# A change to a kernel

A Trainium2 kernel in Tile. Each change is traced through the code before it is run; then its result is given, and at the end why.

## The inputs

From the reference program:

~~~python
D_MODEL = 4096
BATCH = 1
SEQ = 256
DEPTH = 1
MIX_WIDTH = D_MODEL
CONV_WIDTH_CH = MIX_WIDTH // 2
ATTN_HEADS = 16
HEAD_DIM = 128
ATTN_WIDTH = ATTN_HEADS * HEAD_DIM
CONV_KERNEL = 31
DILATED_PATTERNS = ((128, 1), (512, 4), (2048, 16))
ATTN_BLOCK = 128
REL_BUCKETS = 32
REL_MAX_DISTANCE = 1024
NORM_EPS = 1e-6
LN_EPS = 1e-5
NEG_INF = -1e30
IN_SPLITS = (CONV_WIDTH_CH, CONV_WIDTH_CH, CONV_WIDTH_CH,
             ATTN_WIDTH, ATTN_WIDTH, ATTN_WIDTH, ATTN_WIDTH)
IN_WIDTH = sum(IN_SPLITS)
kernel_name = "hybrid_conformer_conv_dilated_window_attn_encoder"
_drawn_inputs = setup_inputs
def setup_inputs(seed: int = 0) -> dict:
    key = jax.random.key(seed)
    ks = jax.random.split(key, 12)
    f32 = jnp.float32
    x = jax.random.normal(ks[0], (BATCH, SEQ, D_MODEL), f32)
    norm_g = 1.0 + 0.02 * jax.random.normal(ks[1], (DEPTH, D_MODEL), f32)
    w_in = jax.random.normal(ks[2], (DEPTH, D_MODEL, IN_WIDTH), f32) * D_MODEL ** -0.5
    q_norm_g = 1.0 + 0.02 * jax.random.normal(ks[3], (DEPTH, HEAD_DIM), f32)
    k_norm_g = 1.0 + 0.02 * jax.random.normal(ks[4], (DEPTH, HEAD_DIM), f32)
    rel_bias = 0.5 * jax.random.normal(ks[5], (REL_BUCKETS, ATTN_HEADS), f32)
    conv_w = jax.random.normal(ks[6], (DEPTH, CONV_KERNEL, CONV_WIDTH_CH), f32) * CONV_KERNEL ** -0.5
    conv_b = 0.02 * jax.random.normal(ks[7], (DEPTH, CONV_WIDTH_CH), f32)
    conv_ln_g = 1.0 + 0.02 * jax.random.normal(ks[8], (DEPTH, CONV_WIDTH_CH), f32)
    conv_ln_b = 0.02 * jax.random.normal(ks[9], (DEPTH, CONV_WIDTH_CH), f32)
    w_out = jax.random.normal(ks[10], (DEPTH, MIX_WIDTH, D_MODEL), f32) * MIX_WIDTH ** -0.5
    return {"x": x, "norm_g": norm_g, "w_in": w_in, "q_norm_g": q_norm_g, "k_norm_g": k_norm_g,
            "rel_bias": rel_bias, "conv_w": conv_w, "conv_b": conv_b, "conv_ln_g": conv_ln_g,
            "conv_ln_b": conv_ln_b, "w_out": w_out}
def setup_inputs(seed=0):
    import zlib
    import numpy as np
    out = dict(_drawn_inputs(seed))
    spreads = {}
    factors = {'norm_g': 7.086,
     'q_norm_g': 8.0,
     'k_norm_g': 8.0,
     'conv_b': 5.978,
     'conv_ln_g': 8.0,
     'conv_ln_b': 8.0}
    for name, (base, spread) in spreads.items():
        noise = np.random.default_rng([zlib.crc32(name.encode()), seed]).standard_normal(out[name].shape)
        drawn = base * np.exp(spread * noise) if base else spread * noise
        out[name] = __import__('jax').numpy.asarray(drawn.astype(out[name].dtype))
    for name, factor in factors.items():
        out[name] = (out[name] * factor).astype(out[name].dtype)
    return out
~~~

## The kernel

This version passes the check below.

~~~python
import math
from collections import deque
from contextlib import ExitStack
import numpy as np
import concourse.bass as bass
import concourse.tile as tile
from concourse import mybir
from concourse._compat import with_exitstack
F32 = mybir.dt.float32
F32R = mybir.dt.float32r
AF = mybir.ActivationFunctionType
ALU = mybir.AluOpType
AX = mybir.AxisListType
P = 128
S = 256
D = 4096
KT = D // P
NH = 16
DH = 128
CW = 2048
TAPS = 31
MID = TAPS // 2
NORM_EPS = 1e-6
LN_EPS = 1e-5
SCALE = DH ** -0.5
NEG = -1e30
RB = 32
NDEL = 2 * S
DVE_STEP, ACT_STEP = 950, 1400
AHEAD = 3
RAW = 3
XN_LOAD = {1 + (5 * c + 1) // 2: c for c in range(8)}
XN_SQUARE = {n + 5 + s: (c, s) for n, c in XN_LOAD.items() for s in range(2)}
EVAC_TABLE = {"conv": AF.Sigmoid, "agv": AF.Silu, "gate": AF.Silu}
C_VAL, C_GLU, C_GATE, C_Q, C_K, C_V, C_AG = (2048 * i for i in range(7))
GROUPS = [("conv", cb, C_GLU + 512 * cb, C_VAL + 512 * cb) for cb in range(4)]
for _hg in range(4):
    GROUPS.append(("agv", _hg, C_AG + 512 * _hg, C_V + 512 * _hg))
    GROUPS.append(("qk", _hg, C_Q + 512 * _hg, C_K + 512 * _hg))
GROUPS += [("gate", gp, C_GATE + 1024 * gp, C_GATE + 1024 * gp + 512) for gp in range(2)]
N_IN = len(GROUPS)
GROUPS += [("out", og, 1024 * og, 1024 * og + 512) for og in range(4)]
FUSED = (0, 1, 2, 3, 4, 5)
OUT_ORDERS = [(8, 9, 10, 0, 6, 1, 11, 2, 7, 3, 12, 4, 13, 5, 14, 15)]
OUT_ORDERS += 3 * [(8, 9, 0, 10, 1, 11, 2, 6, 3, 7, 4, 12, 5, 13, 14, 15)]
W_SLOTS, W_MORE = 8, 2
VECS = {"conv_b": 0, "ln_g": 16, "ln_b": 32, "q_g": 48, "k_g": 49}
def _relative():
    bucket, pattern = np.zeros(NDEL, np.int64), np.zeros(NDEL, np.float32)
    half, exact, dmax = RB // 2, RB // 4, 1024
    for m in range(NDEL):
        d = m - (S - 1)
        n = abs(d)
        if n < exact:
            b = n
        else:
            b = exact + int(
                np.float32(np.log(np.float32(n) / np.float32(exact)))
                / np.float32(math.log(dmax / exact))
                * np.float32(half - exact)
            )
            b = min(b, half - 1)
        b += half if d > 0 else 0
        bucket[m] = b
        c = int(n <= 64) + int(n % 4 == 0 and n <= 256) + int(n % 16 == 0 and n <= 1024)
        pattern[m] = math.log(c) if c else NEG
    return bucket, pattern
class Lane:
    def __init__(self, width):
        self.gens = deque()
        self.width = width
    def add(self, gen):
        self.gens.append(gen)
    def step(self, left):
        spent = 0
        for gen in list(self.gens)[: self.width]:
            if min(left) <= 0:
                break
            try:
                cost = next(gen) or 0
            except StopIteration:
                self.gens.remove(gen)
                continue
            cost = cost if isinstance(cost, tuple) else (cost, 0)
            for i in range(2):
                left[i] -= cost[i]
            spent += sum(cost)
        return spent
@with_exitstack
def layer_kernel(
    ctx: ExitStack,
    tc: tile.TileContext,
    x,
    x_cols,
    w,
    vecs,
    conv_w,
    bias_rows,
    y,
):
    nc = tc.nc
    xs = x[0].rearrange("(s p) d -> p s d", p=P)
    const = ctx.enter_context(tc.tile_pool(name="const", bufs=1))
    sb = ctx.enter_context(tc.tile_pool(name="sb", bufs=1))
    ps = ctx.enter_context(tc.tile_pool(name="ps", bufs=1, space=bass.MemoryType.PSUM))
    def t4(name):
        return sb.tile([P, 4, 256], F32, tag="c4", bufs=15, name=name)
    def t2(name):
        return sb.tile([P, 512], F32, tag="t2", bufs=6, name=name)
    def h2(name):
        return t2(name).rearrange("p (a b) -> p a b", a=2)
    def side(name):
        return ps.tile([P, 512], F32, tag="side", bufs=4, name=name)
    ones = const.tile([P, P], F32, name="ones")
    nc.vector.memset(ones, 1.0 / CW)
    def rsqrt(src, shape, mul, eps, name):
        n = int(np.prod(shape[1:]))
        tag = "rs_small" if n <= 32 else "rs_big"
        v = sb.tile(shape, F32, tag=tag, bufs=6, name=name + "v")
        r = sb.tile(shape, F32, tag=tag, bufs=6, name=name + "r")
        t = sb.tile(shape, F32, tag=tag, bufs=6, name=name + "t")
        cost = 60 + n
        nc.vector.tensor_scalar(v, src, mul, eps, op0=ALU.mult, op1=ALU.add)
        yield cost
        nc.scalar.activation(r, v, AF.Sqrt)
        yield
        nc.vector.reciprocal(r, r)
        nc.vector.tensor_mul(t, r, r)
        yield 3 * cost
        nc.vector.tensor_mul(t, t, v)
        nc.vector.tensor_scalar(t, t, -0.5, 1.5, op0=ALU.mult, op1=ALU.add)
        nc.vector.tensor_mul(r, r, t)
        yield 3 * cost
        return r
    warm = const.tile([P, 1], F32, name="warm")
    first_x = const.tile([P, KT + S], F32, name="first_x")
    g_cols = first_x[:, 0:KT]
    vec_cols = const.tile([P, 50], F32, name="vec_cols")
    def col(nm, i=0):
        return vec_cols[:, VECS[nm] + i : VECS[nm] + i + 1]
    n_pairs = KT // 2
    groups, n_in = GROUPS, N_IN
    NG = len(groups)
    raw_tiles = {}
    def load_pair(j, cuts=(0, 2048), between=None):
        g, jj = divmod(j, n_pairs)
        if g >= NG:
            return
        if groups[g][0] == "out":
            jj = (OUT_ORDERS[g - n_in][jj] + n_pairs // 2) % n_pairs
        rt = sb.tile([P, 2048], F32, tag="raw", bufs=RAW, name=f"raw{j}")
        raw_tiles[j] = rt.rearrange("p (k c) -> p k c", k=2)
        for lo, hi in zip(cuts, cuts[1:]):
            nc.sync.dma_start(rt[:, lo:hi], w[g, jj, :, lo:hi])
            if between and hi == 1024:
                between()
    w_split = {}
    def ws(name):
        return sb.tile([P, 1024], F32R, tag="ws", bufs=W_SLOTS, name=name)
    def split_w(n):
        j, kk = divmod(n, 2)
        src = raw_tiles[j][:, kk]
        wh, wl = ws(f"wh{n}"), ws(f"wl{n}")
        if n:
            nc.scalar.copy(wh, src)
            nc.vector.tensor_sub(wl, src, wh.bitcast(F32))
        else:
            a, b = slice(0, 512), slice(512, 1024)
            nc.vector.tensor_copy(wh[:, a], src[:, a])
            split_x(0)
            nc.scalar.copy(wh[:, b], src[:, b])
            for c in (a, b):
                nc.vector.tensor_sub(wl[:, c], src[:, c], wh[:, c].bitcast(F32))
        w_split[n] = (wh, wl)
        if kk == 1:
            del raw_tiles[j]
            load_pair(j + RAW)
    xh, xl = {}, {}
    def new_split(k, nm):
        h = sb.tile([P, S], F32R, tag="xh", bufs=KT, name=f"{nm}h{k}")
        l = sb.tile([P, S], F32R, tag="xl", bufs=KT, name=f"{nm}l{k}")
        return h, l
    ss = const.tile([P, 2, 8], F32, name="ss")
    xT, x_chunks = {}, {}
    def load_xT(k0, n, queue):
        t = t4(f"xT{k0}")
        queue.dma_start(
            t[:, :n, :].rearrange("p a b -> p (a b)"),
            x_cols[:, KT + S * k0 : KT + S * (k0 + n)],
        )
        for i in range(n):
            xT[k0 + i] = t[:, i, :]
    def load_x(c):
        t = t4(f"x{c}").rearrange("p a b -> p (a b)").rearrange("p (s d) -> p s d", s=2)
        nc.sync.dma_start(t, xs[:, :, 512 * c : 512 * c + 512])
        x_chunks[c] = t
    def square_x(c, s):
        junk = t2(f"junk{c}_{s}")
        nc.scalar.activation(
            junk, x_chunks[c][:, s, :], AF.Square, accum_out=ss[:, s, c : c + 1]
        )
    def split_x(k):
        h, l = new_split(k, "x")
        src = xT.pop(k)
        nc.scalar.activation(h, src, AF.Copy, scale=g_cols[:, k : k + 1])
        nc.vector.scalar_tensor_tensor(
            l, src, g_cols[:, k : k + 1], h.bitcast(F32), op0=ALU.mult, op1=ALU.subtract
        )
        xh[k], xl[k] = h, l
    state = {}
    def finish_rstd():
        tot = const.tile([P, 2], F32, name="sstot")
        nc.vector.reduce_sum(tot, ss, axis=AX.X)
        r = yield from rsqrt(tot, [P, 2], 1.0 / D, NORM_EPS, "rx")
        keep = const.tile([P, 2], F32, name="rstd")
        nc.vector.tensor_copy(keep, r)
        state["rstd"] = [keep[:, s : s + 1] for s in range(2)]
    gqk = const.tile([P, 1], F32, name="gqk")
    wT = const.tile([P, 16, TAPS], F32, name="wT")
    bias_dram = tc.dram_tile([NH, NDEL], F32, name="bias_dram")
    def setup_gen():
        for _ in range(8):
            yield
        nc.sync.dma_start(vec_cols, vecs)
        nc.sync.dma_start(wT.rearrange("p a b -> p (a b)"), conv_w)
        for _ in range(4):
            yield
        nc.vector.tensor_mul(gqk, col("q_g"), col("k_g"))
        yield
        tb = t4("tb").rearrange("p a b -> p (a b)")[0:NH, :]
        nc.sync.dma_start(tb, bias_rows)
        for _ in range(4):
            yield
        nc.vector.tensor_add(tb[:, :NDEL], tb[:, :NDEL], tb[:, NDEL:])
        nc.sync.dma_start(bias_dram, tb[:, :NDEL])
        yield 600
    aT, cT, mixA = {}, {}, {}
    conv_ready = {}
    def backwards(ap):
        *lead, (step, n) = ap.ap
        return bass.AP(
            tensor=ap.tensor, offset=ap.offset + (n - 1) * step, ap=[*lead, [-step, n]]
        )
    def turn(tile_, name, flip=False):
        tmp = t4(name)
        src = tile_.rearrange("p a b -> p (a b)")
        flat = tmp.rearrange("p a b -> p (a b)")
        for s in range(2):
            nc.vector.transpose(flat[:, 512 * s : 512 * s + 512], src[:, 512 * s : 512 * s + 512])
            yield 620
        blocks = flat.rearrange("p (s t b x) -> p s t b x", s=2, t=4, b=4)
        dst = src.rearrange("p (t s a x) -> p s t a x", t=4, s=2, a=4)
        for b in range(4):
            for a in range(4):
                v = blocks[32 * a : 32 * a + 32, :, :, b, :]
                to = 3 - a if flip else a
                nc.scalar.copy(
                    dst[32 * b : 32 * b + 32, :, :, to, :], backwards(v) if flip else v
                )
                if a % 2 == 1:
                    yield 0, 620
    def glu_post(cb, a):
        yield
        yield from turn(a, f"turn_a{cb}")
        aT[cb] = a
        conv_ready[cb] = True
    def conv_gen(cb):
        while cb not in conv_ready:
            yield
        a = aT[cb]
        c = cT[cb] = t4(f"cT{cb}")
        for tp in range(0, 4, 2):
            for t in (tp, tp + 1):
                ch = 4 * cb + t
                nc.vector.tensor_scalar(
                    c[:, t, :], a[:, t, :], wT[:, ch, MID : MID + 1], col("conv_b", ch),
                    op0=ALU.mult, op1=ALU.add,
                )
                yield 335
            for k in range(TAPS):
                sh = k - MID
                if sh == 0:
                    continue
                lo, hi = max(0, -sh), min(S, S - sh)
                for t in (tp, tp + 1):
                    ch = 4 * cb + t
                    nc.vector.scalar_tensor_tensor(
                        c[:, t, lo:hi], a[:, t, lo + sh : hi + sh], wT[:, ch, k : k + 1],
                        c[:, t, lo:hi], op0=ALU.mult, op1=ALU.add,
                    )
                    yield 335
    def bcast4(ap):
        return bass.AP(tensor=ap.tensor, offset=ap.offset, ap=[ap.ap[0], [0, 4], [1, S]])
    def channel_mean(srcs, name):
        tot = sb.tile([P, S], F32, tag="rs_big", bufs=6, name=name + "tot")
        for i, make in enumerate(srcs):
            v = make()
            if i:
                part = sb.tile([P, S], F32, tag="rs_big", bufs=6, name=f"{name}p{i}")
            else:
                part = tot
            nc.vector.reduce_sum(part, v.rearrange("p t s -> p s t"), axis=AX.X)
            yield 1135
            if i:
                nc.vector.tensor_add(tot, tot, part)
                yield 335
        yield
        yield
        pm = side(name + "pm")
        nc.tensor.matmul(pm[:, :S], ones, tot, start=True, stop=True)
        yield
        return pm
    conv_done = {}
    def ln_gen():
        pm = yield from channel_mean([lambda cb=cb: cT[cb] for cb in range(4)], "mu")
        mu = sb.tile([P, S], F32, tag="rs_big", bufs=6, name="mu")
        nc.scalar.copy(mu, pm[:, :S])
        yield
        for cb in range(4):
            nc.vector.tensor_sub(cT[cb], cT[cb], bcast4(mu))
            yield 1135
        def square(cb):
            sq = t4(f"sq{cb}")
            nc.scalar.activation(sq, cT[cb], AF.Square)
            return sq
        pv = yield from channel_mean([lambda cb=cb: square(cb) for cb in range(4)], "va")
        r = yield from rsqrt(pv[:, :S], [P, S], 1.0, LN_EPS, "rc")
        for cb in range(4):
            nc.vector.tensor_mul(cT[cb], cT[cb], bcast4(r))
            yield 1135
        for cb in range(4):
            for t in range(4):
                ch = 4 * cb + t
                nc.scalar.activation(
                    cT[cb][:, t, :], cT[cb][:, t, :], AF.Silu,
                    bias=col("ln_b", ch), scale=col("ln_g", ch),
                )
                if t % 2 == 1:
                    yield 900
            conv_done[cb] = True
    mix_ready = {}
    def gate_post(cb, g):
        yield
        yield from turn(g, f"turn_g{cb}")
        while cb not in conv_done:
            yield
        for t in range(4):
            nc.vector.tensor_mul(cT[cb][:, t, :], cT[cb][:, t, :], g[:, t, :])
            mix_ready[NH + 4 * cb + t] = cT[cb][:, t, :]
            yield 335
    def ag_post(hg, ag):
        yield
        yield from turn(ag, f"turn_ag{hg}")
        mixA[hg] = ag
    vt, qt, kt = {}, {}, {}
    qk_ready = {}
    def qk_norm(hg):
        st = sb.tile([P, 16], F32, tag="rs_small", bufs=6, name=f"ssqk{hg}")
        both = (qt[hg], kt[hg])
        for i, src in enumerate(both):
            sq = t4(f"sq{hg}_{i}")
            nc.scalar.activation(sq, src, AF.Square)
            yield 0, 1000
            yield
            for s in range(2):
                o = 8 * i + 4 * s
                v = sq.rearrange("p a b -> p (a b)")[:, 512 * s : 512 * s + 512]
                nc.vector.reduce_sum(
                    st[:, o : o + 4], v.rearrange("p (h d) -> p h d", h=4), axis=AX.X
                )
                yield 600
        r = yield from rsqrt(st, [P, 16], 1.0 / DH, NORM_EPS, f"rqk{hg}")
        for i, src in enumerate(both):
            for s in range(2):
                v = src.rearrange("p a b -> p (a b)")[:, 512 * s : 512 * s + 512]
                v = v.rearrange("p (h d) -> p h d", h=4)
                a = r[:, 8 * i + 4 * s : 8 * i + 4 * s + 4]
                rb = bass.AP(tensor=a.tensor, offset=a.offset, ap=[a.ap[0], [1, 4], [0, DH]])
                nc.vector.tensor_mul(v, v, rb)
                yield 600
        yield from turn(qt[hg], f"turn_q{hg}", flip=True)
        yield from turn(kt[hg], f"turn_k{hg}")
        yield
        nc.vector.tensor_scalar_mul(kt[hg], kt[hg], gqk)
        yield 650
        qk_ready[hg] = True
    def head_gen(hg, hh):
        h = 4 * hg + hh
        hs = slice(DH * hh, DH * hh + DH)
        while hg not in qk_ready:
            yield
        T = sb.tile([P, 384], F32, tag="toep", bufs=2, name=f"T{h}")
        nc.sync.dma_start(
            T,
            bass.AP(
                tensor=bias_dram.tensor,
                offset=bias_dram.offset + h * NDEL,
                ap=[[1, P], [1, 384]],
            ),
        )
        psc = side(f"psc{h}").rearrange("p (i j) -> p i j", i=2)
        for it in range(2):
            nc.tensor.matmul(
                psc[:, it, :], qt[hg][:, hh, P * it : P * it + P], kt[hg][:, hh, :],
                start=True, stop=True,
            )
        yield
        pr = t2(f"pr{h}")
        pi = pr.rearrange("p (i j) -> p i j", i=2)
        window = bass.AP(tensor=T.tensor, offset=T.offset + P, ap=[T.ap[0], [-P, 2], [1, 256]])
        nc.vector.scalar_tensor_tensor(pi, psc, SCALE, window, op0=ALU.mult, op1=ALU.add)
        nm = sb.tile([P, 2], F32, tag="st", bufs=8, name=f"nm{h}")
        z = sb.tile([P, 2], F32, tag="st", bufs=8, name=f"z{h}")
        nc.vector.reduce_max(nm, pi, axis=AX.X, negate=True)
        yield 1200
        for it in range(2):
            nc.scalar.activation(
                pi[:, it, :], pi[:, it, :], AF.Exp,
                bias=nm[:, it : it + 1], accum_out=z[:, it : it + 1],
            )
        yield 0, 700
        nc.vector.reciprocal(z, z)
        for it in range(2):
            nc.vector.tensor_scalar_mul(pi[:, it, :], pi[:, it, :], z[:, it : it + 1])
        yield 600
        tmp = t2(f"turn_p{h}")
        nc.vector.transpose(tmp, pr)
        yield 620
        blocks = tmp.rearrange("p (i j b x) -> p j i b x", i=2, j=2, b=4)
        dst = pr.rearrange("p (j i a x) -> p j i a x", j=2, i=2, a=4)
        for b in range(4):
            for a in range(4):
                nc.scalar.copy(
                    dst[32 * b : 32 * b + 32, :, :, 3 - a, :],
                    backwards(blocks[32 * a : 32 * a + 32, :, :, b, :]),
                )
            yield 0, 800
        yield
        pT = pr.rearrange("p (j i) -> p j i", j=2)
        po = side(f"po{h}")
        for jt in range(2):
            nc.tensor.matmul(
                po[:, :S], vt[hg][:, jt, hs], pT[:, jt, :], start=jt == 0, stop=jt == 1
            )
        yield
        m = mixA[hg][:, hh, :]
        nc.vector.tensor_mul(m, m, po[:, :S])
        mix_ready[h] = m
        yield 400
    mh, ml = {}, {}
    progress = {"in": -1}
    mx = {}
    def mix_split_gen():
        for i in range(KT):
            j, odd = OUT_ORDERS[0][i // 2], i % 2
            kk = 2 * j + odd
            while not (kk in mix_ready and progress["in"] >= i + 2):
                yield
            if j in FUSED:
                if odd:
                    yield from mix_fuse(j)
                continue
            h, l = new_split(kk, "m")
            src = mix_ready[kk]
            nc.scalar.copy(h, src)
            nc.vector.tensor_sub(l, src, h.bitcast(F32))
            mh[kk], ml[kk] = h, l
            yield 335
    def mix_fuse(j):
        a0, a1 = mix_ready[2 * j], mix_ready[2 * j + 1]
        a11, a21, a12, a22 = a0[:, :P], a0[:, P:], a1[:, :P], a1[:, P:]
        sums = t2(f"mix_sums{j}")
        s1, s2, s3, s4 = (sums[:, P * i : P * i + P] for i in range(4))
        nc.vector.tensor_add(s1, a21, a22)
        nc.vector.tensor_sub(s2, s1, a11)
        yield 400
        nc.vector.tensor_sub(s3, a11, a21)
        nc.vector.tensor_sub(s4, a12, s2)
        yield 400
        b0, b1 = new_split(2 * j, "m"), new_split(2 * j + 1, "m")
        more = sb.tile([P, 2, 512], F32R, tag="c4", bufs=15, name=f"mx{j}")
        parts = [[b[:, :P] for b in b0], [b[:, P:] for b in b0], b1]
        parts.append([more[:, i, : 3 * P] for i in range(2)])
        for (h, l), src in zip(parts, (a11, s1, a1, sums[:, P:])):
            nc.scalar.copy(h, src)
            nc.vector.tensor_sub(l, src, h.bitcast(F32))
            yield 300, 300
        names = {"a11": parts[0], "s1": parts[1]}
        names["a12"] = [b[:, :P] for b in b1]
        names["a22"] = [b[:, P:] for b in b1]
        for i in range(3):
            names[f"s{i + 2}"] = [more[:, hl, P * i : P * i + P] for hl in range(2)]
        mx[j] = names
    fg, gate_lane, mix_lane, conv_lane = Lane(3), Lane(1), Lane(1), Lane(1)
    fg.add(setup_gen())
    for cb in range(4):
        conv_lane.add(conv_gen(cb))
    conv_lane.add(ln_gen())
    mix_lane.add(mix_split_gen())
    left = [0, 0]
    def pump():
        for i, quota in enumerate((DVE_STEP, ACT_STEP)):
            left[i] = min(left[i] + quota, quota)
        for _ in range(3):
            mix_lane.step(left)
        gate_lane.step(left)
        fg.step(left)
        for _ in range(8):
            if not conv_lane.step(left):
                break
    xr_tiles = {}
    def add_out(g, e, s, acc, queues=(nc.sync,)):
        c, n = groups[g][2 + e], 512 // len(queues)
        for i, queue in enumerate(queues):
            t = xr_tiles[(g, e)][:, s, n * i : n * i + n]
            nc.vector.tensor_add(t, t, acc[:, n * i : n * i + n])
            queue.dma_start(y[0][P * s : P * s + P, c + n * i : c + n * i + n], t)
    def evacuate(g, e, accs):
        kind, idx = groups[g][:2]
        rstd = state.get("rstd")
        if kind == "conv" and e == 1:
            pair = state["sig"]
        else:
            tile_ = t4(f"{kind}{idx}_{e}")
            pair = tile_.rearrange("p a b -> p (a b)").rearrange("p (s c) -> p s c", s=2)
        for s in range(2):
            t = pair[:, s, :]
            if kind == "conv" and e == 0:
                nc.scalar.activation(t, accs[s], AF.Sigmoid, scale=rstd[s])
                state["sig"], state["sig_tile"] = pair, tile_
            elif kind == "conv":
                nc.vector.scalar_tensor_tensor(t, accs[s], rstd[s], t, op0=ALU.mult, op1=ALU.mult)
            elif kind == "gate" or (kind == "agv" and e == 0):
                nc.scalar.activation(t, accs[s], AF.Silu, scale=rstd[s])
            elif s == 0:
                nc.vector.tensor_scalar_mul(t, accs[s], rstd[s])
            else:
                nc.scalar.activation(t, accs[s], AF.Copy, scale=rstd[s])
        if kind == "conv" and e == 1:
            fg.add(glu_post(idx, state["sig_tile"]))
        elif kind == "gate":
            gate_lane.add(gate_post(2 * idx + e, tile_))
        elif kind == "agv" and e == 0:
            fg.add(ag_post(idx, tile_))
        elif kind == "agv":
            vt[idx] = pair
        elif kind == "qk" and e == 0:
            qt[idx] = tile_
        elif kind == "qk":
            kt[idx] = tile_
            fg.add(qk_norm(idx))
            for hh in range(4):
                fg.add(head_gen(idx, hh))
    accs = {}
    def products(n, e, part):
        g, k = divmod(n, KT)
        if k == 0 and part == 0:
            accs[(g, e)] = [
                ps.tile([P, 512], F32, tag="acc", bufs=4, name=f"acc{g}_{e}_{s}") for s in range(2)
            ]
        h, l = xh[k], xl[k]
        wp = w_split[n][part][:, 512 * e : 512 * e + 512]
        for s in range(2):
            a = accs[(g, e)][s]
            hs, ls = h[:, P * s : P * s + P], l[:, P * s : P * s + P]
            if part == 0:
                nc.tensor.matmul(a, hs, wp, start=k == 0, stop=False)
                nc.tensor.matmul(a, ls, wp, start=False, stop=False)
            else:
                nc.tensor.matmul(a, hs, wp, start=False, stop=k == KT - 1)
        if part == 1:
            if k == KT - 1:
                evacuate(g, e, accs.pop((g, e)))
            if e == 1:
                del w_split[n]
    class Out:
        def __init__(self):
            self.held = {"ws": 0, "c4": 0}
            self.tags = {}
            self.settled = False
            self.parts = {}
            self.todo = deque()
            for u in range((NG - n_in) * n_pairs):
                og, slot = divmod(u, n_pairs)
                j = OUT_ORDERS[og][slot]
                make = self.split_fused if j in FUSED else self.split_plain
                self.todo.extend((n, f, u) for n, f in make(u))
        def tile(self, name, of):
            tag = "ws" if self.held["ws"] < W_SLOTS else "c4"
            self.held[tag] += 1
            self.tags.setdefault(of, []).append(tag)
            bufs = W_SLOTS if tag == "ws" else 15
            return sb.tile([P, 1024], F32R, tag=tag, bufs=bufs, name=name)
        def free(self, of):
            for tag in self.tags.pop(of):
                self.held[tag] -= 1
        def step(self, most=W_SLOTS):
            if not self.todo or sum(self.held.values()) + self.todo[0][0] > most:
                return False
            _, f, u = self.todo.popleft()
            f()
            if not self.todo or self.todo[0][2] != u:
                j = n_in * n_pairs + u
                del raw_tiles[j]
                load_pair(j + RAW)
            return True
        def split_plain(self, u):
            def part(k):
                src = raw_tiles[n_in * n_pairs + u][:, k]
                h, l = self.tile(f"oh{u}_{k}", (u, k)), self.tile(f"ol{u}_{k}", (u, k))
                nc.scalar.copy(h, src)
                nc.vector.tensor_sub(l, src, h.bitcast(F32))
                self.parts[(u, k)] = (h, l)
            return [(2, lambda k=k: part(k)) for k in range(2)]
        def split_fused(self, u):
            kept = {}
            def halves(name, of):
                return self.tile(f"{name}_{u}", (u, of)).rearrange("p (a c) -> p a c", a=2)
            def both(name, src):
                h, l = halves(f"{name}h", name), halves(f"{name}l", name)
                nc.scalar.copy(h, src)
                return h, l
            def low(h, l, src):
                nc.vector.tensor_sub(l, src, h.bitcast(F32))
            def keep(names, h, l):
                for i, nm in enumerate(names):
                    self.parts[(u, nm)] = (h[:, i, :], l[:, i, :])
            def one():
                r = raw_tiles[n_in * n_pairs + u].rearrange("p k (e c) -> p (k e) c", e=2)
                kept["r"] = r
                t13 = kept["t13"] = t4(f"t13_{u}").rearrange("p a b -> p (a b)").rearrange(
                    "p (a c) -> p a c", a=2
                )
                nc.vector.tensor_sub(t13, r[:, 1:4:2, :], r[:, 0:2, :])
                h, l = both("b", r[:, 0:3:2, :])
                low(h, l, r[:, 0:3:2, :])
                keep(("b11", "b21"), h, l)
            def two():
                r, t13 = kept["r"], kept["t13"]
                t24 = kept["t24"] = t4(f"t24_{u}").rearrange("p a b -> p (a b)").rearrange(
                    "p (a c) -> p a c", a=2
                )
                h, l = both("t13", t13)
                nc.vector.tensor_sub(t24[:, 0, :], r[:, 3, :], t13[:, 0, :])
                low(h, l, t13)
                keep(("t1", "t3"), h, l)
            def three():
                r, t24 = kept["r"], kept["t24"]
                nc.vector.tensor_sub(t24[:, 1, :], r[:, 2, :], t24[:, 0, :])
                hl = halves("b22s", "b22")
                nc.scalar.copy(hl[:, 0, :], r[:, 3, :])
                low(hl[:, 0, :], hl[:, 1, :], r[:, 3, :])
                self.parts[(u, "b22")] = (hl[:, 0, :], hl[:, 1, :])
            def four():
                h, l = both("t24", kept["t24"])
                low(h, l, kept["t24"])
                keep(("t2", "t4"), h, l)
            return [(2, one), (2, two), (1, three), (2, four)]
        def bank(self, og, name, tag):
            return ps.tile([P, 512], F32, tag=tag, bufs=4, name=f"{name}_{og}")
        def triple(self, acc, a, b, start, stop):
            nc.tensor.matmul(acc, a[0], b[0], start=start, stop=False)
            nc.tensor.matmul(acc, a[1], b[0], start=False, stop=False)
            nc.tensor.matmul(acc, a[0], b[1], start=False, stop=stop)
        def before(self):
            while self.step(W_SLOTS + (W_MORE if self.settled else 0)):
                pass
        def run(self):
            for og in range(NG - n_in):
                self.group(og)
        def group(self, og):
            tags = ("acc", "side") if og % 2 == 0 else ("side", "acc")
            g = n_in + og
            one = {n: self.bank(og, n, tags[0]) for n in ("c11", "c21", "c12", "c22")}
            more = None
            fused_left = len(FUSED)
            for slot, j in enumerate(OUT_ORDERS[og]):
                u = og * n_pairs + slot
                self.settled |= slot == 10
                if slot == 9:
                    for e in range(2):
                        c = groups[g][2 + e]
                        t = t4(f"xr{g}_{e}").rearrange("p a b -> p (a b)")
                        t = t.rearrange("p (s c) -> p s c", s=2)
                        nc.sync.dma_start(t, xs[:, :, c : c + 512])
                        xr_tiles[(g, e)] = t
                if j in FUSED:
                    if more is None:
                        import sys as _s
                        while j not in mx or fg.gens:
                            _s.stderr.write(f"PUMP og{og} slot{slot} {j in mx} {len(fg.gens)}\n")
                            pump()
                        more = {n: self.bank(og, n, tags[1]) for n in ("m1", "m5", "m6", "m7")}
                    first, last = fused_left == len(FUSED), fused_left == 1
                    self.fused(u, j, one, more, first, last)
                    fused_left -= 1
                    if last:
                        self.add_more(g, more)
                else:
                    self.plain(g, u, j, one, slot == 0, slot == n_pairs - 1)
        def fused(self, u, j, one, more, first, last):
            while j not in mx:
                pump()
            a = mx[j]
            rows = (
                (more["m1"], "a11", "b11", ""), (one["c11"], "a12", "b21", "b"),
                (more["m5"], "s1", "t1", ""), (more["m7"], "s3", "t3", "t13"),
                (one["c12"], "s4", "b22", "b22"),
                (more["m6"], "s2", "t2", ""), (one["c21"], "a22", "t4", "t24"),
            )
            for i, (acc, an, bn, freed) in enumerate(rows):
                self.before()
                own = acc in more.values()
                self.triple(acc, a[an], self.parts.pop((u, bn)), own and first, own and last)
                if freed:
                    self.free((u, freed))
                if i in (2, 5):
                    pump()
        def plain(self, g, u, j, one, first, last):
            for k in (2 * j, 2 * j + 1):
                while k not in mh:
                    pump()
            if last:
                for e in range(2):
                    for s in range(2):
                        for k in range(2):
                            self.before()
                            self.plain_block(u, j, k, s, e, one, False, k == 1)
                        end = g == NG - 1 and (s, e) == (1, 1)
                        add_out(g, e, s, one[f"c{s + 1}{e + 1}"],
                                (nc.scalar, nc.sync) if end else (nc.sync,))
                for k in range(2):
                    del self.parts[(u, k)]
                    self.free((u, k))
                return
            for k in range(2):
                for e in range(2):
                    self.before()
                    for s in range(2):
                        self.plain_block(u, j, k, s, e, one, first and k == 0, False)
                del self.parts[(u, k)]
                self.free((u, k))
                pump()
        def plain_block(self, u, j, k, s, e, one, start, stop):
            h, l = mh[2 * j + k], ml[2 * j + k]
            a = (h[:, P * s : P * s + P], l[:, P * s : P * s + P])
            b = tuple(t[:, 512 * e : 512 * e + 512] for t in self.parts[(u, k)])
            self.triple(one[f"c{s + 1}{e + 1}"], a, b, start, stop)
        def add_more(self, g, more):
            r = [[xr_tiles[(g, e)][:, s, :] for e in range(2)] for s in range(2)]
            m1, u, v = t2(f"m1s{g}"), t2(f"us{g}"), t2(f"vs{g}")
            nc.scalar.copy(m1, more["m1"])
            nc.vector.tensor_add(r[0][1], r[0][1], more["m5"])
            nc.vector.tensor_add(r[1][1], r[1][1], more["m5"])
            nc.vector.tensor_add(u, m1, more["m6"])
            nc.vector.tensor_add(v, u, more["m7"])
            for dst, src in ((r[0][0], m1), (r[0][1], u), (r[1][0], v), (r[1][1], v)):
                nc.vector.tensor_add(dst, dst, src)
    out = Out()
    nc.scalar.dma_start(first_x, x_cols[:, 0 : KT + S])
    xT[0] = first_x[:, KT:]
    load_pair(0, (0, 512, 1024, 2048), between=lambda: load_xT(1, 1, nc.sync))
    load_xT(2, 2, nc.sync)
    load_pair(1, (0, 1024, 2048))
    load_xT(4, 4, nc.sync)
    load_pair(2)
    load_xT(8, 4, nc.sync)
    nc.scalar.copy(warm, ones[:, 0:1])
    spin = side("spin")
    for _ in range(7):
        nc.tensor.matmul(spin[:, :P], ones, ones, start=True, stop=True)
    split_w(0)
    split_x(1)
    split_w(1)
    for n in range(n_in * KT):
        g, k = divmod(n, KT)
        if g == n_in - 1:
            progress["in"] = k
            import sys as _s
            _s.stderr.write(f"k{k} fg{len(fg.gens)} gl{len(gate_lane.gens)} mh{len(mh)} mx{len(mx)} ready{len(mix_ready)}\n")
        if n == 0:
            for part in range(2):
                for e in range(2):
                    products(n, e, part)
            for m in (2, 3):
                split_x(m)
                split_w(m)
            rstd_steps = finish_rstd()
        else:
            products(n, 0, 0)
            if k == KT - 1:
                products(n, 0, 1)
            if k > 0 and n > 1:
                products(n - 1, 1, 0)
                products(n - 1, 1, 1)
            if n + 3 < KT:
                split_x(n + 3)
            if n + AHEAD < n_in * KT:
                split_w(n + AHEAD)
            else:
                out.step()
            if k < KT - 1:
                products(n, 0, 1)
            else:
                products(n, 1, 0)
                products(n, 1, 1)
        if n % 4 == 0 and 12 + n < KT:
            load_xT(12 + n, 4, nc.sync)
        if n in XN_LOAD:
            load_x(XN_LOAD[n])
        if n in XN_SQUARE:
            square_x(*XN_SQUARE[n])
        if k == KT - 3 and groups[g][0] in EVAC_TABLE:
            nc.scalar.activation(warm, ones[:, 0:1], EVAC_TABLE[groups[g][0]])
        if 26 <= n <= 28:
            next(rstd_steps)
        elif n == 29:
            list(rstd_steps)
        pump()
    progress["in"] = KT + 2
    out.run()
def _layout(i):
    def cols(a):
        return a.reshape(-1, P).T
    w_in, w_out = i["w_in"][0], i["w_out"][0]
    n_pairs = KT // 2
    bucket, pattern = _relative()
    w = np.empty((len(GROUPS), n_pairs, P, 2, 2, 512), np.float32)
    for g, (kind, _, *firsts) in enumerate(GROUPS):
        src = w_out if kind == "out" else w_in
        for e, c in enumerate(firsts):
            part = src[:, c : c + 512].reshape(n_pairs, 2, P, 512)
            w[g, :, :, :, e] = part.transpose(0, 2, 1, 3)
    x_cols = i["x"][0].T.reshape(KT, P, S).transpose(1, 0, 2).reshape(P, KT * S)
    vecs = [i[n][0] for n in ("conv_b", "conv_ln_g", "conv_ln_b", "q_norm_g", "k_norm_g")]
    return {
        "x": i["x"],
        "x_cols": np.concatenate([cols(i["norm_g"][0]), x_cols], axis=1),
        "w": w.reshape(len(GROUPS), n_pairs, P, 2048),
        "vecs": np.concatenate([cols(v) for v in vecs], axis=1),
        "conv_w": i["conv_w"][0].T.reshape(16, P, TAPS).transpose(1, 0, 2).reshape(P, -1),
        "bias_rows": np.concatenate(
            [i["rel_bias"].T[:, bucket], np.tile(pattern, (NH, 1))], axis=1
        ),
    }
_OUT = ((1, S, D), "float32")
def kernel(**inputs):
    import concourse.bacc as _bacc
    from concourse.bass_utils import run_bass_kernel_spmd as _run
    nc = _bacc.Bacc("TRN2", target_bir_lowering=False, num_devices=1)
    arrays, args = {}, []
    feed = _layout({name: np.asarray(a) for name, a in inputs.items()})
    for name, a in feed.items():
        a = np.ascontiguousarray(a)
        arrays[f"in_{name}_dram"] = a
        args.append(
            nc.dram_tensor(
                f"in_{name}_dram", a.shape, mybir.dt.from_np(a.dtype), kind="ExternalInput"
            ).ap()
        )
    args.append(
        nc.dram_tensor(
            "out_dram", _OUT[0], mybir.dt.from_np(np.dtype(_OUT[1])), kind="ExternalOutput"
        ).ap()
    )
    with tile.TileContext(nc) as tc, tc.manual_schedule():
        layer_kernel(tc, *args)
    r = _run(nc, [arrays], core_ids=[0])
    return r.results[0]["out_dram"]
~~~

## The check

Each version is built for the chip and then run in the instruction-level simulator with its race detector on. The run must end, and the outputs must be finite and agree with the reference within bounds. A version can fail by a data race, a semaphore race, a deadlock, NaN or inf, wrong values, a read of memory that it has not written, or a refusal by the build. The simulator fills memory that was never written with NaN and refuses most reads of bytes that still belong to an earlier tile. Tile gives a tile its slot at its first write; tiles of one tag take their slots in the order in which the code first writes them, while other ready work may be reordered; a deadlock over slots is found when the kernel is built.

## Change 1, to the kernel above

~~~diff
--- before.py
+++ after.py
@@ -26,7 +26,7 @@
 NEG = -1e30
 RB = 32
 NDEL = 2 * S
-DVE_STEP, ACT_STEP = 950, 1400
+STEP, GATE_STEP = (950, 1400), (1300, 1600)
 AHEAD = 3
 RAW = 3
 XN_LOAD = {1 + (5 * c + 1) // 2: c for c in range(8)}
@@ -257,8 +257,7 @@
                 nc.scalar.copy(
                     dst[32 * b : 32 * b + 32, :, :, to, :], backwards(v) if flip else v
                 )
-                if a % 2 == 1:
-                    yield 0, 620
+            yield 0, 1240
     def glu_post(cb, a):
         yield
         yield from turn(a, f"turn_a{cb}")
@@ -451,21 +450,28 @@
     progress = {"in": -1}
     mx = {}
     def mix_split_gen():
-        for i in range(KT):
-            j, odd = OUT_ORDERS[0][i // 2], i % 2
-            kk = 2 * j + odd
-            while not (kk in mix_ready and progress["in"] >= i + 2):
+        waiting, done = list(OUT_ORDERS[0]), 0
+        while waiting:
+            for j in waiting:
+                if 2 * j in mix_ready and 2 * j + 1 in mix_ready:
+                    break
+            else:
                 yield
+                continue
+            while progress["in"] < done + 3:
+                yield
+            waiting.remove(j)
+            done += 2
             if j in FUSED:
-                if odd:
-                    yield from mix_fuse(j)
+                yield from mix_fuse(j)
                 continue
-            h, l = new_split(kk, "m")
-            src = mix_ready[kk]
-            nc.scalar.copy(h, src)
-            nc.vector.tensor_sub(l, src, h.bitcast(F32))
-            mh[kk], ml[kk] = h, l
-            yield 335
+            for kk in (2 * j, 2 * j + 1):
+                h, l = new_split(kk, "m")
+                src = mix_ready[kk]
+                nc.scalar.copy(h, src)
+                nc.vector.tensor_sub(l, src, h.bitcast(F32))
+                mh[kk], ml[kk] = h, l
+                yield 335
     def mix_fuse(j):
         a0, a1 = mix_ready[2 * j], mix_ready[2 * j + 1]
         a11, a21, a12, a22 = a0[:, :P], a0[:, P:], a1[:, :P], a1[:, P:]
@@ -499,12 +505,12 @@
     mix_lane.add(mix_split_gen())
     left = [0, 0]
     def pump():
-        for i, quota in enumerate((DVE_STEP, ACT_STEP)):
+        for i, quota in enumerate(GATE_STEP if progress["in"] >= 0 else STEP):
             left[i] = min(left[i] + quota, quota)
-        for _ in range(3):
-            mix_lane.step(left)
         gate_lane.step(left)
         fg.step(left)
+        for _ in range(2):
+            mix_lane.step(left)
         for _ in range(8):
             if not conv_lane.step(left):
                 break
@@ -700,6 +706,8 @@
                     self.plain(g, u, j, one, slot == 0, slot == n_pairs - 1)
         def fused(self, u, j, one, more, first, last):
             while j not in mx:
+                import sys as _s
+                _s.stderr.write(f"PUMP u{u} j {j}\n")
                 pump()
             a = mx[j]
             rows = (
@@ -719,6 +727,8 @@
         def plain(self, g, u, j, one, first, last):
             for k in (2 * j, 2 * j + 1):
                 while k not in mh:
+                    import sys as _s
+                    _s.stderr.write(f"PUMP u{u} k {k}\n")
                     pump()
             if last:
                 for e in range(2):
@@ -774,8 +784,8 @@
     split_w(1)
     for n in range(n_in * KT):
         g, k = divmod(n, KT)
-        if g == n_in - 1:
-            progress["in"] = k
+        if groups[g][0] == "gate":
+            progress["in"] = max(k - KT * (n_in - 1 - g), 0)
             import sys as _s
             _s.stderr.write(f"k{k} fg{len(fg.gens)} gl{len(gate_lane.gens)} mh{len(mh)} mx{len(mx)} ready{len(mix_ready)}\n")
         if n == 0:
~~~

### Trace

1. The diff, in order.
 - Constants: `STEP` (950, 1400) and `GATE_STEP` (1300, 1600) replace one quota pair; they are Python budgets only.
 - `turn`: one `yield 0, 1240` per four copies instead of two of 620; the same copies on the same `c4` tiles.
 - `mix_split_gen`: takes the first ready pair of `waiting` instead of fixed order; touches `xh`/`xl` (32 slots each), `t2` (6), `c4` (15).
 - `pump`: gate and fg lanes go first, mix is stepped twice instead of three times, quota chosen by `progress["in"]`.
 - `fused`, `plain`: stderr prints.
 - Main loop: `progress["in"]` is set in both gate groups.

2. Progress values. `GROUPS` holds 4 conv, 8 agv/qk and 2 gate, so `n_in` is 14 and the gate groups are g=12 and 13. For g=12, `max(k - 32, 0)` is 0 for every k; for g=13 it is k. Before g=12 it is -1, so `STEP` applies there. After the loop it is 34.

3. Could a mix split take an `xh` slot that a later matmul still reads? Pair number d of splits needs slots 2d and 2d+1. The old gate for split i was `progress >= i + 2`; for i = done+1 that is done+3, exactly `while progress["in"] < done + 3`. First trip: done 0 needs k=3, when `products(n - 1, 1, ...)` has already issued the last reads of `xh[1]`. Middle: done 14 needs 17. Last: done 30 needs 33, and 34 is set before `out.run()`. The slots are freed by reads earlier in the code.

4. Names. `mh`, `ml` and `mx` are keyed by kk and j, not by order, and `plain` and `fused` pump until `k not in mh` or `j not in mx` becomes false. Each pair is removed from `waiting` once, outside the `for` over it. Both halves are tested against `mix_ready` before `mix_fuse` reads them, and its old guard covered the same two keys. Values do not depend on order.

5. Does out-of-order mixing overfill `c4`? Each fused pair keeps a `more` tile to the end. Heads 0 and 1 finish long before the gates, so the generator selects j=0 early and then sits in the progress loop. The risk is `more` tiles requested while cT (4), gates (2), mixA (4), vt/qt/kt of hg 3 (3) and a turn `tmp` live: 14 already, so a third `more` there would make 16 (the second, of j=1, is first written after the last read of mixA[0] and makes 15). The pumps decide it.

6. Pumps by hand. `qk_norm(3)` is added at n=383 and has 29 yields when nothing blocks it, so `qk_ready[3]` is set near n=413 and heads 12 and 13 issue psc there. Head 14 issues at 415, when gates 0 and 1 enter their lane.
 - k=0, 1: gate turn takes 620 DVE each; heads drain the rest and go negative.
 - k=2 to 5: gate turn takes 1240 ACT each; with an 800 copy of head 12 the ACT budget ends negative, so mix is not stepped.
 - k=6, 7: gate multiplies; heads again empty the budget.
 - k=8: left is about (965, 100) after the heads; mix starts j=0, two yields of 400.
 - k=9: gate 0's last multiply is issued before mix in this pump; then `more` for j=0 is requested. Live: cT 4, gate 1, mixA 4, hg 3 three, `more` one: 13 of 15.

7. Next trips. j=0 ends near k=11. By then `mix_ready` holds 16 to 19, so j=8 and 9 lead `waiting` and go next, releasing cT[0]. Head 15 issues its psc near k=12, the last read of qt[3] and kt[3]. Live then is about cT 4, one gate, mixA 4, vt 1, `tmp` 1, `more` 1: 12. Each later pair of fused j adds two and releases one mixA, while cT tiles and vt[3] leave. No trip reaches 16 in this count.

8. This rests on `conv_done` existing by k=6; otherwise mix would run on j=1, 2, ... with all cT live. Conv needs 496 steps of 335, about 166k, and the layer norm about 20k, against some 375 pumps of 950 less roughly 80k for attention. Coarser ACT costs can block `conv_lane.step` in some pumps through `min(left) <= 0`, but tens of pumps are spare. The estimate leaves it finished before n=415.

9. The output phase. Gates 2 and 3 enter at n=447. Each needs about 11 pumps, fewer than before since a turn now has 6 yields instead of 10. `group(0)` pumps twice or more per slot, so about 18 to 20 pass before slot 10, where `settled` allows two more `c4` tiles. Live there: six `more`, two `xr`, t13 and t24, two weight tiles, cT[3] and its gate: 14. A `tmp` still turning would give 15. Before that, out.step in g=13 splits only j=8 and 9, filling eight `ws` and no `c4`.

10. `t2`, six slots: three heads could hold `pr` and `turn_p` each, and `mix_sums` would be a seventh. At k=8 head 12's `turn_p` is already read out and head 14 has none, so four live plus sums is five. Later at most two heads run with both tiles: four plus one. `add_more` comes after `fg.gens` is empty, so its three tiles plus one sums fit.

11. PSUM. `side` is still guarded by `while j not in mx or fg.gens`, and j=8 at slot 0 needs the layer norm finished, so `pm` is gone. The `acc` banks of `one` follow the last evacuation.

12. Can a pump loop never end? With fg and gate lanes draining, quotas refill every pump, so mix reaches a positive budget; the gates feed j=12 to 15. Every `waiting` item becomes ready.

13. Ordering of accesses: no semaphore is handwritten, and Tile orders tile accesses. The operands of each instruction are unchanged. The riskiest access is the early `more` tile in `c4`; what closes it is that `gate_lane.step(left)` and `fg.step(left)` spend the budget before mix, so gate 0 is already multiplied. The forecast is a pass, with a slot deadlock at build the remaining danger if the pump count drifts.

Verdict before the run: it passes the check (chance of passing: 77 in 100).

### Result

The version passed the check.

## Why change 1 passed

A near version deadlocked:

~~~text
DeadlockException: Deadlock detected!
Tile mx2_9179 (needed by I-9202, InstTensorCopy from kernel.py::491) is waiting for a slot of tag 'c4' of pool 'sb' (bufs=15); all of that tag's slots are held by agv1_0_4836, agv2_0_6233, agv3_0_7603, agv3_1_7622, cT0_1018, cT1_1954, cT2_2927, cT3_3872, gate0_0_8941, gate0_1_8960, mx0_9057, mx1_9127, qk3_0_8309, qk3_1_8328, turn_g0_8984.
Tile raw217_9223 (needed by I-9224, InstDMACopy from kernel.py::154) is waiting for a slot of tag 'raw' of pool 'sb' (bufs=3); all of that tag's slots are held by raw214_9074, raw215_9119, raw216_9171.
[cut]
~~~

From that version to this one:

~~~diff
--- before.py
+++ after.py
@@ -27,5 +27,5 @@
 RB = 32
 NDEL = 2 * S
-DVE_STEP, ACT_STEP = 950, 1400
+STEP, GATE_STEP = (950, 1400), (1300, 1600)
 AHEAD = 3
 RAW = 3
@@ -506,10 +506,10 @@
     left = [0, 0]
     def pump():
-        for i, quota in enumerate((DVE_STEP, ACT_STEP)):
+        for i, quota in enumerate(GATE_STEP if progress["in"] >= 0 else STEP):
             left[i] = min(left[i] + quota, quota)
-        for _ in range(3):
-            mix_lane.step(left)
         gate_lane.step(left)
         fg.step(left)
+        for _ in range(2):
+            mix_lane.step(left)
         for _ in range(8):
             if not conv_lane.step(left):
@@ -785,6 +785,6 @@
     for n in range(n_in * KT):
         g, k = divmod(n, KT)
-        if g == n_in - 1:
-            progress["in"] = k
+        if groups[g][0] == "gate":
+            progress["in"] = max(k - KT * (n_in - 1 - g), 0)
             import sys as _s
             _s.stderr.write(f"k{k} fg{len(fg.gens)} gl{len(gate_lane.gens)} mh{len(mh)} mx{len(mx)} ready{len(mix_ready)}\n")
~~~

The easiest place to break was tag `c4`, 15 slots. The greedy `mix_split_gen` takes finished head pairs early, and each `mix_fuse` asks for a `more` tile held until the output products.

The near version shows that. Its message lists 15 holders: cT0 to cT3, agv1_0, agv2_0, agv3_0, agv3_1, qk3_0, qk3_1, gate0_0, gate0_1, turn_g0, mx0 and mx1. mx2 was the sixteenth request. Likely the remaining reads of turn_g0 and the qk3 tiles come later in the code, so their slots cannot be freed first. The stalled raw217 is likely a consequence. From the raw numbers, mx2 was asked for in the pump at k=8 or 9 of the last gate group.

That version stepped `mix_lane` first, three times a pump, on a quota of 950 and 1400. Here `gate_lane.step(left)` and `fg.step(left)` spend the budget before two mix steps. `GATE_STEP` applies from the first gate group, since `progress["in"]` is already 0 there, so the heads advance faster. By the trace's schedule the first `more` comes at k=9, with 13 slots live. Which of the three edits suffices alone is not run. The slot rule comes from the message.

On a chip. No chip run of this version is shown, and a pass in the simulator leaves that open.

The trace in hindsight. Steps 5 to 7 decided it: they named the `c4` overflow that the near version hit. Step 13 named the lane order, one of the three edits that together avoid it.

Step 6, "29 yields", is false: 8 + 4 + 4 + 12 + 2 is 30. Step 8, "the layer norm about 20k", is false: as charged it is 5545 + 4540 + 5545 + 2212 + 4540 + 7200, or 29582. Step 9, "filling eight `ws`", is false: `out.step()` runs at n=445, 446 and 447, two tiles each, so six, and only half of j=9 is split. None changes the finding.

Steps 6 to 8 rested on estimated pump timing. The pass settles that no tag deadlocked; the exact live counts remain not run.

To carry over. When a background generator in a Tile kernel may take work in readiness order, count the pool slots its long-lived tiles hold against tiles whose last reads come later in the code. Check which lane spends the step budget first.
